# A change to a kernel

A Trainium2 kernel in raw Bass. Each change is traced through the code before it is run; then its result is given, and at the end why.

## The inputs

From the reference program:

~~~python
D_MODEL = 1024
BATCH = 1
SEQ = 1024
DEPTH = 2
SSM_HEADS = 16
SSM_HEAD_DIM = 64
SSM_INNER = SSM_HEADS * SSM_HEAD_DIM
SSM_GROUPS = 2
SSM_STATE = 128
SSM_CONV = 5
SSM_CHUNK = 128
SSM_XBC = SSM_INNER + 2 * SSM_GROUPS * SSM_STATE
POOL_WIDTH = D_MODEL
POOL_WINDOWS = (2, 4, 8, 16)
POOL_GROUP = POOL_WIDTH // len(POOL_WINDOWS)
EVEN_IN = SSM_INNER + SSM_XBC + 2 * SSM_HEADS + POOL_WIDTH
EVEN_MIX = SSM_INNER + POOL_WIDTH
ATT_HEADS = 8
ATT_HEAD_DIM = 64
ATT_BLOCK = 128
REL_BUCKETS = 32
REL_MAX_DIST = 128
FF = 2816
FF_CONV = 3
EPS = 1e-6
N_EVEN = (DEPTH + 1) // 2
N_ODD = DEPTH // 2
kernel_name = 'hybrid_ssd_pool_diffattn_encoder'
~~~

The reference program's inputs, by name, type and shape:

~~~text
x: float32 [1, 1024, 1024]
c: float32 [1, 1024]
norm_g: float32 [2, 4, 1024]
w_ada: float32 [2, 1024, 6144]
b_ada: float32 [2, 6144]
e_w_in: float32 [1, 1024, 3616]
e_conv_w: float32 [1, 5, 1536]
e_conv_b: float32 [1, 1536]
e_dt_bias: float32 [1, 2, 16]
e_a_log: float32 [1, 2, 16]
e_d_skip: float32 [1, 16]
e_ssm_norm: float32 [1, 1024]
e_pool_w: float32 [1, 4, 256, 256]
e_pool_scale: float32 [1, 1024]
e_w_out: float32 [1, 2048, 1024]
o_w_qkv: float32 [1, 1024, 3072]
o_lam_q1: float32 [1, 64]
o_lam_k1: float32 [1, 64]
o_lam_q2: float32 [1, 64]
o_lam_k2: float32 [1, 64]
o_subln: float32 [1, 128]
o_w_o: float32 [1, 1024, 1024]
rel_table: float32 [32, 8]
f_w_up: float32 [2, 1024, 5632]
f_conv_w: float32 [2, 3, 2816]
f_conv_b: float32 [2, 2816]
f_w_down: float32 [2, 2816, 1024]
~~~

## The kernel

This version passes the check below. Parts that the changes do not touch are left out, as marked.

~~~python
from contextlib import ExitStack
import numpy as np
import concourse.bass as bass
from concourse import mybir
P = 128
SEQ = 1024
D = 1024
KT = D // P
CH = SEQ // P
HALF = 512
SSM_HEADS, SSM_HEAD_DIM, SSM_GROUPS, SSM_STATE = 16, 64, 2, 128
HPG = SSM_HEADS // SSM_GROUPS
# ... lines 13 to 28 left out
U_DT, U_U, U_XS, U_Z = 0, 1, 9, 21
U_OUTB, U_OUTA = 29, 37
U_FFN0, U_ATT, U_WO, U_FFN1 = 45, 111, 135, 143
U_END = 209
ADA_START, ADA_XS, ADA_Z, ADA_END = 8, 24, 34, 48
ADA_PE, ADA_POOL, ADA_DVE = (0, 1, 4), (2, 6), (3, 5, 7)
ADA_IN_XS = (1, 1, 1, 1, 1, 0, 1, 1, 1, 1, 1, 0)
def build(nc, io, out):
    ctx = ExitStack()
    with ctx:
        base = (nc.sbuf_base + 31) // 32 * 32
        KB = 1024
        def at(name, kb, shape, dt=F32):
            return nc.alloc_sbuf_tensor_at(name, shape, dt, offset=base + int(kb * KB))
        def sem(name):
            return ctx.enter_context(nc.semaphore(name))
        X = at("x_res", 0, [P, KT, SEQ])
        Hh = at("h_hi", 32, [P, KT, SEQ], F32R)
        Hl = at("h_lo", 64, [P, KT, SEQ], F32R)
# ... lines 48 to 51 left out
        AR = 120
# ... lines 53 to 55 left out
        O = at("mix_out", AR + 49, [P, KT, SEQ])
# ... lines 57 to 61 left out
        xbc = at("xbc_T", AR, [P, 12, SEQ])
# ... lines 63 to 75 left out
        MS = AR + 82
        ident = at("ident", MS, [P, P])
        ones = at("ones", MS + 0.5, [P, P])
        par = at("params", MS + 1, [P, 4, P])
        mods = at("mods", MS + 3, [P, 96])
# ... lines 81 to 87 left out
        ada_r = [at("ada_part0", AR + 80.25, [P, 256]), at("ada_part1", MS + 4.25, [P, 256])]
        nlam = at("neg_lam", MS + 3.9375, [P, 8])
        NR = ADA_END - ADA_START
        pick = at("pick_row", MS + 5.25, [P, 2 * NR - 1])
# ... lines 92 to 95 left out
        pG = ctx.enter_context(nc.psum_tensor("psum_gemm", [P, 2, 1024], F32))
        pM = ctx.enter_context(nc.psum_tensor("psum_misc", [P, 2, 1024], F32))
        def scratch(name, shape):
            return nc.dram_tensor(name, shape, F32, kind="Internal").ap()
        z_dram = scratch("z_scratch", [KT, P, SEQ])
        yp_dram = scratch("yp_scratch", [KT, P, SEQ])
        acc_dram = scratch("acc_scratch", [KT, P, SEQ])
        o_dram = scratch("o_scratch", [ATT_HEADS, P, SEQ])
# ... lines 104 to 110 stand in the diff
        s_atl, s_lam, s_f, s_fc, s_fs = (sem("att_tables_loaded"), sem("lambda_steps"), sem("bias_rows_done"),
                                                  sem("bias_rows_copied"), sem("bias_saved"))
# ... lines 113 to 143 left out
        def load_unit(sp, u0, i, src):
            s, nk = u0 % 2, src.shape[1]
            if u0 >= 2:
                sp.wait_ge(s_lo, u0 - 1 + 2 * i)
            sp.dma_start(w_raw[:, s, :].rearrange("p (k c) -> p k c", k=nk), src).then_inc(s_loaded[s], 16)
        def split_hi(act, u0, i=0):
            s = u0 % 2
            act.wait_ge(s_loaded[s], 16 * (u0 // 2 + 1) + 16 * i)
            if u0 >= 2:
                act.wait_ge(s_used, u0 - 1 + 2 * i)
            act.activation(w_hi[:, s], w_raw[:, s], ACT.Copy).then_inc(s_hi, 1)
        def split_lo(dve, u0, i=0):
            s = u0 % 2
            dve.wait_ge(s_hi, u0 + 1 + 2 * i)
            dve.tensor_tensor(w_lo[:, s], w_raw[:, s], w_hi[:, s].bitcast(F32), ALU.subtract).then_inc(s_lo, 1)
        def gemm_tile(pe, u0, ps, nk=KT, cw=P, m=0, rh=None, rl=None, k_wait=None, ks=None):
            s = u0 % 2
            for k in ks or range(nk):
                if k_wait:
                    k_wait(k)
                wh = w_hi[:, s, k * cw + m * P:k * cw + m * P + P]
                wl = w_lo[:, s, k * cw + m * P:k * cw + m * P + P]
                for n in range(2):
                    o, c = ps[:, n * HALF:(n + 1) * HALF], slice(n * HALF, (n + 1) * HALF)
                    pe.matmul(o, wh, rh[:, k, c], start=(k == 0), stop=False)
                    pe.matmul(o, wh, rl[:, k, c], start=False, stop=False)
                for n in range(2):
                    o, c = ps[:, n * HALF:(n + 1) * HALF], slice(n * HALF, (n + 1) * HALF)
                    last = pe.matmul(o, wl, rh[:, k, c], start=False, stop=(k == nk - 1))
            return last
        phases = {}
        def barrier(eng, who):
            phases[who] = phases.get(who, 0) + 1
            eng.drain().then_inc(s_phase, 1)
            eng.wait_ge(s_phase, 4 * phases[who])
# ... lines 179 to 201 left out
        def sums_pe(pe, tile, first=True, last=True):
            for c in range(CH):
                mm = pe.matmul(pM[:, 1, c:c + 1], tile[:, c * P:(c + 1) * P], ones[:, 0:1],
# ... lines 205 to 228 left out
        def shift_pe(pe, e, u, x):
            s = (u + x) % 2
            pe.wait_ge(s_lo, u + x + 1)
            for w in (w_hi, w_lo):
                for k in range(KT):
                    mm = pe.matmul(pG[:, 0, 2 * x:2 * x + 2], w[:, s, k * P:(k + 1) * P],
# ... lines 235 to 243 left out
        def unnormed_pe(pe, e, dst):
            n = e // 2 - 1
            pe.wait_ge(s_wf, 32 * (n + 1))
            def unit(k, x):
                for h in range(2):
                    c = slice(h * HALF, (h + 1) * HALF)
                    mm = pe.matmul(dst(x)[:, c], w_f[:, x, k * P:(k + 1) * P], Hf[:, k, c], start=(k == 0), stop=(k == KT - 1))
# ... lines 251 to 267 left out
        def residual(who, eng, e, g, a=None, u=None):
# ... lines 269 to 302 left out
        def norm(who, eng, e, src, a, b, between=None, after_first=None):
# ... lines 304 to 447 left out
        def sp_program(sp):
# ... lines 449 to 469 left out
            for n in range(2):
                sp.dma_start(xin[:, :, n * HALF:(n + 1) * HALF],
                             io["x"][0].rearrange("(c p) d -> p c d", p=P)[:, :, n * HALF:(n + 1) * HALF]
# ... lines 473 to 486 left out
            for u in range(0, U_OUTB):
                if u + 3 < U_OUTB:
                    load_unit(sp, u + 3, 0, unit_src(w_in, 0, 8, in_cols(u + 3), P))
                elif u + 3 < U_OUTB + 2:
# ... lines 491 to 496 stand in the diff
                with sp.Fori(0, n // 2) as i:
                    for s in range(2):
                        load_unit(sp, u0 + s, i, src(2 * i + s))
            pairs(U_OUTB + 2, 6, lambda j: unit_src(w_out, 8, 8, (j + 2) * P, P))
# ... lines 501 to 503 left out
            for v in range(3 * ATT_HEADS):
                if v == 2:
                    load_first(sp, 4, U_ATT, [unit_src(wq, 0, 8, c * P, P) for c in (8, 0)])
                if v == 4:
                    sp.wait_ge(s_resV, res_v(4, KT - 1))
                    sp.dma_start(x_dram.rearrange("k p s -> p k s"), X[:]).then_inc(s_xsp, 16)
                h, j = v // 3, v % 3
# ... lines 511 to 517 stand in the diff
            ffn_stream(sp, 1, U_FFN1)
        def ffn_stream(sp, layer, u0):
# ... lines 520 to 532 left out
            with sp.Fori(0, 4) as i:
                for j in range(12):
                    u = u0 + 18 + j
                    s = u % 2
                    sp.wait_ge(s_lo, u - 1 + 12 * i)
# ... lines 538 to 543 left out
        def setup_pool(pool):
            pool.memset(ident[:], 0.0).then_inc(s_ident, 1)
# ... lines 546 to 551 left out
            pool.memset(pick[:, NR - 1:NR], 1.0).then_inc(s_ident, 1)
# ... lines 553 to 754 left out
        def inproj_dve(dve):
# ... lines 756 to 765 left out
            for j in range(8):
# ... lines 767 to 780 left out
                dve.scalar_tensor_tensor(pg[:, s], w[:, s, 8:8 + SEQ], 1.0 / POOL_WINDOWS[g],
                                         up[:, s, 8:8 + SEQ], ALU.mult, ALU.subtract).then_inc(s_pg, 1)
                for b in ada_of(u)[1 if j >= 4 else 2:]:
                    ada_dve(dve, b)
            for j in range(12):
# ... lines 786 to 788 left out
                for k in range(1, 5):
                    if k > 1:
                        dve.wait_ge(s_cch, 3 * j + k - 1)
                    dve.scalar_tensor_tensor(ca[:, s], cp[:, s, k:k + SEQ], par[:, 1, P_CW + k * 12 + j:P_CW + k * 12 + j + 1],
                                             ca[:, s], ALU.mult, ALU.add).then_inc(s_cch if k < 4 else s_conv, 1)
# ... lines 794 to 800 left out
            dve.tensor_copy(ada_r[1][0:NR, :], pM[0:NR, 1, 512:768]).then_inc(s_mods, 1)
        def inproj_pool(pool):
# ... lines 803 to 823 left out
            for j in range(8):
                u = U_Z + j
                pool.wait_ge(s_evin[u % 2], u // 2 + 1)
                pool.dma_start(z_dram[j], cp[:, j % 2, 0:SEQ]).then_inc(s_zs[j % 2], 16)
# ... lines 828 to 831 left out
        def yp_save(pool, n):
            for m in range(2):
                pool.wait_ge(s_ype, 4 * n + 2 * m + 2)
                pool.dma_start(yp_dram[2 * (3 - n) + m], (ca, tb)[n == 3][:, m, 0:SEQ]).then_inc(s_dts if n == 3 else s_yps[m], 16)
        s_ypl = [sem("o_loaded_first"), sem("o_loaded_rest")]
        LOAD_A = 3
        def load_tiles(pool, dst, dram, n=KT):
# ... lines 839 to 854 stand in the diff
                gemm_tile(pe, u0 + s, pG[:, s], rh=Hh, rl=Hl, k_wait=k_wait if i is first else None
                          ).then_inc(s_used, 1)
            first = 0
            body(first, 0)
            body(first, 1)
            with pe.Fori(1, 4) as i:
# ... lines 861 to 888 stand in the diff
                for h in range(2):
                    if (l, h) != (0, 0):
                        scale_coef(dve, l, h)
                    gate_coef(dve, l, h)
            def shift(n):
                o = SHIFTS[n][0] * 48 + SHIFTS[n][1] * 8
                return mods[:, o:o + 8]
            for n in range(len(SHIFTS)):
                dve.tensor_copy(bhl[:, n, :, 0], shift(n)).then_inc(s_small, 1)
# ... lines 898 to 912 stand in the diff
        mask = at("mask", AR + 65, [P, 2, P])
        maskR = at("mask_r", AR + 66, [P, 2, P], F32R)
# ... lines 915 to 924 left out
        offE = at("off_decay", AR + 79, [P, CH, 32])
# ... lines 926 to 928 left out
        aS = at("a_S", 72, [P, CH, 32])
        csS = at("cs_S", 73, [P, CH, 32])
# ... lines 931 to 941 stand in the diff
        s_sp, s_spe, s_cs2, s_csc = (sem("softplus_steps"), sem("softplus_exp"),
                                                  sem("cumsum_done"), sem("cumsum_copied"))
# ... lines 944 to 948 left out
        s_xw, s_Sp, s_st, s_off, s_tmp, s_yacc = ([sem("xw0"), sem("xw1")], [sem("S0"), sem("S1")],
# ... lines 950 to 952 left out
        s_yt, s_yz = sem("y_transposed"), sem("y_gated")
# ... lines 954 to 956 left out
        def ssd1_pool(pool):
# ... lines 958 to 981 left out
            pool.tensor_copy(identR[:], ident[:]).then_inc(s_sc, 1)
# ... lines 983 to 985 left out
        def ssd1_pe(pe):
# ... lines 987 to 1013 left out
            for g in range(2):
                for c in range(CH):
                    cc = slice(c * P, (c + 1) * P)
                    last = pe.matmul(pM[:, g, cc], xbc[:, 8 + g, cc], xbc[:, 10 + g, cc], start=True, stop=True)
                last.then_inc(s_bt, 1)
            pe.wait_ge(s_csc, 2)
            for c in range(CH):
                last = pe.transpose(pG[0:32, 1, c * P:(c + 1) * P], csS[:, c], ident[:])
            last.then_inc(s_cs2, 1)
# ... lines 1023 to 1028 stand in the diff
                    act.activation(sp_[:, 2], sp_[:, 1], ACT.Exp, scale=-1.0).then_inc(s_spe, 1)
                    act.activation(alog[:], alog[:], ACT.Exp).then_inc(s_spe, 1)
            act.wait_ge(s_csc, 7)
            act.activation(offE[:], arg[:, 0], ACT.Exp).then_inc(s_ex, 1)
            act.activation(w0[:], arg[:, 1], ACT.Exp).then_inc(s_ex, 1)
            act.activation(dec[:], totS[:], ACT.Exp).then_inc(s_ex, 1)
            for g in range(2):
                act.wait_ge(s_bt, g + 3)
                act.activation(Gm[:, g], pM[:, g], ACT.Copy)
            act.wait_ge(s_cs2, 2)
            act.activation(T2[0:32, :], pG[0:32, 1], ACT.Copy).then_inc(s_T2h, 1)
        def ssd1_dve(dve):
# ... lines 1041 to 1067 left out
            for h in range(2):
                dve.tensor_copy(BS[:, 4 * h:4 * h + 4].rearrange("p c n -> p (c n)"), pM[:, h]).then_inc(s_bc, 1)
# ... lines 1070 to 1078 left out
            dve.tensor_tensor(arg[:, 0, :, b], totS[:, :, b], csS[:, :, b], ALU.subtract).then_inc(s_csc, 1)
            dve.tensor_tensor(arg[:, 1, :, f], totS[:, :, f], csS[:, :, f], ALU.subtract).then_inc(s_csc, 1)
# ... lines 1081 to 1086 left out
            dve.tensor_tensor(T2[32:64, :], pG[0:32, 1], T2[0:32, :].bitcast(F32), ALU.subtract).then_inc(s_T2l, 1)
# ... lines 1088 to 1114 left out
        def diag_act(act):
            for h in range(SSM_HEADS):
                for d in range(2):
# ... lines 1118 to 1120 left out
                    for c in range(CH):
                        last = act.activation(E_[:, h % 2, d, c * P:(c + 1) * P], pG[:, d, c * P:(c + 1) * P], ACT.Exp,
                                              bias=csb[:, c, 16 * d + h:16 * d + h + 1])
                    last.then_inc(s_exp, 1)
        def by_chunk(ap):
            return ap.rearrange("p (c q) -> p c q", c=CH)
# ... lines 1127 to 1132 stand in the diff
            for h in range(SSM_HEADS):
                pool.wait_ge(s_exp, 2 * h + 1)
                e = by_chunk(E_[:, h % 2, 0])
                pool.tensor_tensor(e, e, dt_of(0, h), ALU.mult).then_inc(s_xd, 1)
        def diag_dve(dve):
            def evac(h):
                dve.wait_ge(s_y, h + 1)
                ps = pM[:, (h % 4) // 2, (h % 2) * HALF:(h % 2) * HALF + HALF].rearrange("p (c q) -> p c q", c=CH)
                dve.scalar_tensor_tensor(yS[:, :, h * 64:(h + 1) * 64], xS[:, :, h * 64:(h + 1) * 64],
                                         dskip[:, h:h + 1], ps, ALU.mult, ALU.add).then_inc(s_yev, 1)
            for h in range(SSM_HEADS):
                dve.wait_ge(s_exp, 2 * h + 2)
                e = by_chunk(E_[:, h % 2, 1])
# ... lines 1146 to 1150 left out
                dve.tensor_tensor(E_[:, h % 2, 1], E_[:, h % 2, 1], E_[:, h % 2, 0], ALU.add).then_inc(s_sum, 1)
# ... lines 1152 to 1154 left out
                dve.tensor_tensor(W_[:, h % 4], E_[:, h % 2, 1], Gm[:, h // HPG], ALU.mult).then_inc(s_M, 1)
            for h in range(SSM_HEADS - 4, SSM_HEADS):
                evac(h)
        def heads_of(t, c, d):
# ... lines 1159 to 1182 stand in the diff
                c = t if d == 0 else CH - 1 - t
                pool.wait_ge(s_tmp[d], t)
                if n[0]:
# ... lines 1186 to 1191 stand in the diff
                    if t >= 1:
                        pool.wait_ge(s_Sp[d], t)
                    pool.tensor_tensor(as_heads(xw[:, d]), as_heads(xS[:, c]), heads_of(wS, c, d), ALU.mult
# ... lines 1195 to 1211 stand in the diff
                        dve.tensor_tensor(as_heads(st[:, d]), as_heads(st[:, d]), heads_of(dec, c, d), ALU.mult
# ... lines 1213 to 1224 stand in the diff
            for j in range(KT):
                if j >= 2:
                    pe.wait_ge(s_yz, j - 1)
                for c in range(CH):
                    last = pe.transpose(pG[:, j % 2, c * P:(c + 1) * P], yS[:, c, j * P:(j + 1) * P], ident[:])
# ... lines 1230 to 1232 left out
        def gate_dve(dve):
            for j in range(KT):
# ... lines 1235 to 1241 stand in the diff
        acc_in = at("acc_in", AR, [P, KT, SEQ])
# ... lines 1243 to 1248 stand in the diff
                act.wait_ge(s_eva, j + 1)
            o_squares_act(act, 2, ready)
        def outa_dve(dve):
            dve.wait_ge(s_acl, 16)
            for j in range(8):
                dve.wait_ge(s_used, U_OUTA + j + 1)
                dve.tensor_tensor(O[:, j], pG[:, j % 2], acc_in[:, j], ALU.add).then_inc(s_eva, 1)
                split_lo(dve, U_OUTA + j + 2)
                if j:
                    o_square_dve(dve, 2, j)
        def outa_pool(pool):
            pool.dma_start(acc_in[:], acc_dram.rearrange("k p s -> p k s")).then_inc(s_acl, 16)
        act_h = at("ffn_act_hi", AR, [P, 4, SEQ], F32R)
        act_l = at("ffn_act_lo", AR + 16, [P, 4, SEQ], F32R)
        gp = at("gate_in", AR + 32, [P, SEQ + 2])
        gc = at("gate_act", AR + 36.25, [P, SEQ])
        s_gev, s_vev, s_dev = sem("gate_evacuated"), sem("gated"), [sem("down_evacuated0"), sem("down_evacuated1")]
# ... lines 1266 to 1273 left out
        def ffn_pe(pe, L, u0):
            def up(t, uu, i):
                n = 22 * L + t
                pe.wait_ge(s_lo, uu + 1 + 12 * i)
                pe.wait_ge(s_gev, n + 1 + 4 * i)
                gemm_tile(pe, uu, pG[:, 0], rh=Hh, rl=Hl).then_inc(s_used, 1)
                pe.wait_ge(s_lo, uu + 2 + 12 * i)
                pe.wait_ge(s_vev, n + 1 + 4 * i)
                gemm_tile(pe, uu + 1, pG[:, 1], rh=Hh, rl=Hl).then_inc(s_used, 1)
            def down(j, uu, i, nk, cw, base_t, base_up):
                nm = cw // P
                pe.wait_ge(s_lo, uu + 1 + 12 * i)
                for m in range(nm):
                    t = j * nm + m
                    pe.wait_ge(s_dev[t % 2], 24 * L + (base_t + t) // 2 + 1 + 4 * i)
                    kw = (lambda k: pe.wait_ge(s_al, 22 * L + base_up + k + 1 + 4 * i)) if t == 0 else None
                    last = gemm_tile(pe, uu, pM[:, t % 2], nk, cw, m, act_h, act_l, kw)
                    last.then_inc(s_used if m == nm - 1 else s_dn, 1)
# ... lines 1292 to 1296 left out
            pe.wait_ge(s_lo, u0 + 4)
            ready = normed(pe, 3 + 4 * L)
            for step in range(KT + LAG):
                for x in range(2):
# ... lines 1301 to 1307 left out
                    mm = gemm_tile(pe, u0 + 2 + x, pG[:, x], rh=Hh, rl=Hl, ks=(k,))
                    if k == KT - 1:
                        mm.then_inc(s_used, 1)
# ... lines 1311 to 1321 left out
        def ffn_next_act(act, u, i=0):
            s = u % 2
            act.wait_ge(s_loaded[s], 16 * (u // 2 + 1) + 96 * i)
            act.wait_ge(s_used, u - 1 + 12 * i)
            act.activation(w_hi[:, s], w_raw[:, s], ACT.Copy).then_inc(s_hi, 1)
# ... lines 1327 to 1329 left out
        def ffn_first_act(act, L, u0):
            act.wait_ge(s_init, 8 + 2 * (L + 1))
            act.wait_ge(s_pair, KT * (2 * L + 1))
            act.activation(gp[:, 1:1 + SEQ], pG[:, 0], ACT.Copy).then_inc(s_gev, 1)
            act.activation(v_raw[:], pG[:, 1], ACT.Copy).then_inc(s_raw, 1)
# ... lines 1335 to 1388 left out
        def ffn_dve(dve, L, u0):
            def up(t, slot, uu, i, first=False):
# ... lines 1391 to 1402 left out
                dve.tensor_scalar(gc[:], gp[:, 0:SEQ], cw[:, ds(P_FCW + t + 4 * i, 1)],
                                  par[:, 2, ds(P_FCB + n + 4 * i, 1)], ALU.mult, ALU.add).then_inc(s_fch, 1)
                dve.wait_ge(s_fch, 2 * n + 1 + 8 * i)
                dve.scalar_tensor_tensor(gc[:], gp[:, 1:1 + SEQ], cw[:, ds(P_FCW + 22 + t + 4 * i, 1)], gc[:],
                                         ALU.mult, ALU.add).then_inc(s_fch, 1)
                dve.wait_ge(s_fch, 2 * n + 2 + 8 * i)
                dve.scalar_tensor_tensor(gc[:], gp[:, 2:2 + SEQ], cw[:, ds(P_FCW + 44 + t + 4 * i, 1)], gc[:],
                                         ALU.mult, ALU.add).then_inc(s_fconv, 1)
# ... lines 1411 to 1415 left out
                if first:
                    dve.scalar_tensor_tensor(gc[:], v_raw[:], c_in[:, 1:2], gc[:], ALU.add, ALU.mult).then_inc(s_vev, 1)
                    ffn_next_dve(dve, u0 + 5)
                else:
                    dve.wait_ge(s_used, uu + 2 + 12 * i)
# ... lines 1421 to 1424 left out
                dve.tensor_tensor(act_l[:, slot], gc[:], act_h[:, slot].bitcast(F32), ALU.subtract).then_inc(s_al, 1)
            def down(j, uu, i, cw, base_t, base_dn, squares=False):
                nm = cw // P
                for m in range(nm):
                    t = j * nm + m
                    if m == nm - 1:
                        dve.wait_ge(s_used, uu + 1 + 12 * i)
                    else:
                        dve.wait_ge(s_dn, 26 * L + base_dn + j * (nm - 1) + m + 1 + 4 * i)
                    if base_dn:
                        dve.wait_ge(s_dev[t % 2], 24 * L + (base_t + t) // 2 + 1 + 4 * i)
                        dve.tensor_tensor(O[:, t], O[:, t], pM[:, t % 2], ALU.add).then_inc(s_dev[t % 2], 1)
                    else:
                        dve.tensor_copy(O[:, t], pM[:, t % 2]).then_inc(s_dev[t % 2], 1)
# ... lines 1439 to 1475 left out
        o_ss = at("o_squares", AR + 80.75, [P, 2, 8])
        o_sd = at("o_std", AR + 80.8125, [P, 2, 8])
# ... lines 1478 to 1485 stand in the diff
        s_strip2 = [sem("strip_loaded0"), sem("strip_loaded1")]
        s_qk, s_add, s_pe, s_r, s_a = (sem("scores_done"), sem("bias_added"), sem("probs_done"), sem("ratio_steps"),
# ... lines 1488 to 1510 left out
        def group_done(eng, h, j, n):
            if n == 0:
                eng.wait_ge(s_half, 3 * h + j - 1)
            else:
                eng.wait_ge(s_used, U_ATT + 3 * h + j + 1)
        def mms_pe(pe, h, j, n, i0, i1):
# ... lines 1517 to 1519 left out
            for i in range(i0, i1):
                k, x = i // 3, i % 3
                w = (w_hi, w_hi, w_lo)[x][:, s, k * P:(k + 1) * P]
                mm = pe.matmul(ps, w, (Hh, Hl, Hh)[x][:, k, c], start=(i == 0), stop=(i == 23))
            if i1 == 24:
                mm.then_inc(s_half if n == 0 else s_used, 1)
# ... lines 1526 to 1531 left out
        def att_first_act(act):
            act.wait_ge(s_pair, 2 * KT)
            for j in range(2):
                act.activation(t_kq[j][:], pG[:, 1 - j], ACT.Copy, scale=(1.0, -ATT_DH ** -0.5)[j]).then_inc(s_raw, 1)
        def att_first_dve(dve):
            for j in range(2):
                dve.wait_ge(s_raw, 1 + j + 1)
                dve.tensor_tensor(t_kq[j][:], t_kq[j][:], pM[:, 1], ALU.mult).then_inc(s_small, 1)
# ... lines 1540 to 1544 left out
        def att_pe(pe):
# ... lines 1546 to 1548 left out
            def piece(lo, hi):
                while lo < hi:
# ... lines 1551 to 1553 left out
                    if i0 == 0:
                        if n == 0:
                            pe.wait_ge(s_lo, U_ATT + 3 * h + j + 1)
# ... lines 1557 to 1564 left out
            def scores(g):
# ... lines 1566 to 1572 left out
                for n in range(2):
                    for x, (q, k) in enumerate(((qh, kh), (ql, kh), (qh, kl))):
                        for m in range(2):
                            r = slice(64 * m, 64 * m + 64)
                            mm = pe.matmul(pM[:, m, n * HALF:(n + 1) * HALF], q[r, b * P:(b + 1) * P],
# ... lines 1578 to 1580 left out
            def step(src, done, reader, value):
                if last_T[0]:
                    pe.wait_ge(*last_T[0])
                for c in range(CH):
                    mm = pe.transpose(pG[:, 1, c * P:(c + 1) * P], src(c), ident[:])
                mm.then_inc(done, 1)
                last_T[0] = (reader, value)
            def av(g):
# ... lines 1589 to 1594 left out
                for c in range(CH):
                    pe.matmul(o, aT[:, i, 0, c], v_hl[:, h % 2, c], start=(c == 0), stop=False, skip_group_check=True)
                    mm = pe.matmul(o[:, 0:P], aT[:, i, 1, c], v_hl[:, h % 2, c, 0], start=False, stop=(c == CH - 1),
# ... lines 1598 to 1605 left out
            pe.wait_ge(s_lo, U_ATT + 3)
# ... lines 1607 to 1632 left out
        def att_act(act):
# ... lines 1634 to 1638 left out
            def v_copy(h, n):
# ... lines 1640 to 1644 left out
                act.activation(v_t[:, n * HALF:(n + 1) * HALF], bank(h, 2, n), ACT.Copy).then_inc(s_vt, 1)
            def next_w(u):
                act.wait_ge(s_used, u - 1)
# ... lines 1648 to 1655 left out
            def a_hi(g):
# ... lines 1657 to 1659 left out
                act.activation(aT[:, g % 2, 0], pG[:, 1].rearrange("p (c q) -> p c q", c=CH), ACT.Copy).then_inc(s_aTh, 1)
            def o_part(g):
# ... lines 1662 to 1665 left out
                act.activation(o_p[:, i], pG[:, 0, 256 * i + P:256 * i + 2 * P], ACT.Copy, scale=inv[:, g % 8, 0:1]
# ... lines 1667 to 1672 left out
                act.wait_ge(s_osq, CH * (h + 1))
                act.activation(o_sd[:, h % 2], o_ss[:, h % 2], ACT.Sqrt, bias=eps[:, 0:1], scale=1.0 / P).then_inc(s_osd, 1)
# ... lines 1675 to 1681 stand in the diff
                act.wait_ge(s_oT, h + 1)
                act.activation(v_t[:], pG[:, 1], ACT.Copy, scale=nlam[:, 4:5]).then_inc(s_oe, 1)
# ... lines 1684 to 1692 left out
            for g in range(-1, NB):
# ... lines 1694 to 1698 left out
                elif e:
# ... lines 1700 to 1720 left out
        def o_hi(act, k):
            act.wait_ge(s_ord[k == 6], 16)
            act.activation(Hh[:, k], o_raw[:, k], ACT.Copy).then_inc(s_oh, 1)
        def att_dve(dve):
            def kq_lo(h, j, n):
# ... lines 1726 to 1728 left out
                dve.scalar_tensor_tensor(qk[h % 2][i + 1][:, c], bank(h, j, n), (1.0, -ATT_DH ** -0.5)[j],
                                         qk[h % 2][i][:, c].bitcast(F32), ALU.mult, ALU.subtract).then_inc(s_kql, 1)
# ... lines 1731 to 1808 left out
        def att_pool(pool):
# ... lines 1810 to 1817 left out
            for h in range(ATT_HEADS):
# ... lines 1819 to 1828 left out
                if h == 5:
                    pool.wait_ge(s_used, U_WO)
# ... lines 1831 to 1835 left out
        LAST = ATT_HEADS - 1
        def wo_pe(pe):
            pe.wait_ge(s_add, 2 * NB)
            def unit(j, ks):
                if ks[0] == 0:
                    pe.wait_ge(s_lo, U_WO + j + 1)
                    if j >= 2:
                        pe.wait_ge(s_eva, 8 + j - 1)
                return gemm_tile(pe, U_WO + j, pM[:, j % 2], rh=Hh, rl=Hl, ks=ks,
                                 k_wait=(lambda k: pe.wait_ge(s_ol, KT + k + 1)) if j == 0 else None)
# ... lines 1846 to 1848 left out
            for c in range(CH):
                mm = pe.transpose(pG[:, 1, c * P:(c + 1) * P], o_t[:, LAST % 2, c], ident[:])
            mm.then_inc(s_oT, 1)
            unit(0, range(LAST, KT)).then_inc(s_used, 1)
            for j in range(1, 8):
                unit(j, range(KT)).then_inc(s_used, 1)
        def wo_act(act):
            act.wait_ge(s_oT, ATT_HEADS)
            act.activation(Hh[:, LAST], pG[:, 1], ACT.Copy, scale=nlam[:, 4:5]).then_inc(s_oh, 1)
            def ready(j):
                act.wait_ge(s_used, U_WO + j + 1)
# ... lines 1860 to 1862 left out
        def wo_dve(dve):
            dve.wait_ge(s_oh, 2 * KT)
            dve.scalar_tensor_tensor(Hl[:, LAST], pG[:, 1], nlam[:, 4:5], Hh[:, LAST].bitcast(F32), ALU.mult, ALU.subtract
                                     ).then_inc(s_ol, 1)
            for j in range(8):
                dve.wait_ge(s_used, U_WO + j + 1)
                dve.tensor_copy(O[:, j], pM[:, j % 2]).then_inc(s_eva, 1)
# ... lines 1870 to 1882 left out
        def out_act(act):
            for j in range(KT):
                act.wait_ge(s_xT, KT + j + 1)
                act.activation(ost[:, :, j * P:(j + 1) * P], pG[:, j % 2].rearrange("p (c q) -> p c q", c=CH), ACT.Copy
# ... lines 1887 to 1893 left out
        def program(who, e):
            def do(fs):
                if fs.get(who):
                    fs[who](e)
            do(dict(pool=setup_pool, pe=setup_pe, act=setup_act, dve=setup_dve))
            norm(who, e, 0, X, a_of(0), mod_of(0, 0),
# ... lines 1900 to 1919 stand in the diff
            norm(who, e, 3, X, a_of(2), mod_of(0, 3),
                 after_first=dict(act=lambda e: ffn_first_act(e, 0, U_FFN0)).get(who))
            do(dict(pe=lambda e: ffn_pe(e, 0, U_FFN0), act=lambda e: ffn_act(e, 0, U_FFN0),
                    dve=lambda e: ffn_dve(e, 0, U_FFN0)))
            residual(who, e, 4, lambda k: coef[:, 3, k:k + 1], a_of(4), U_ATT)
            do(dict(pe=att_first_pe))
            do(dict(act=att_early_act, dve=att_early_dve))
            norm(who, e, 5, X, a_of(4), mod_of(1, 0), after_first=dict(act=att_first_act, dve=att_first_dve).get(who))
# ... lines 1928 to 1934 stand in the diff
            do(dict(pe=lambda e: ffn_first_pe(e, 1, U_FFN1)))
            do(dict(act=lambda e: ffn_early_act(e, 1, U_FFN1), dve=lambda e: ffn_first_dve(e, 1, U_FFN1)))
            norm(who, e, 7, X, a_of(6), mod_of(1, 3),
                 after_first=dict(act=lambda e: ffn_first_act(e, 1, U_FFN1)).get(who))
            do(dict(pe=lambda e: ffn_pe(e, 1, U_FFN1), act=lambda e: ffn_act(e, 1, U_FFN1),
                    dve=lambda e: ffn_dve(e, 1, U_FFN1)))
            residual(who, e, 8, lambda k: coef[:, 7, k:k + 1])
            do(dict(pe=out_pe, act=out_act))
# ... lines 1943 to 1988 left out
~~~

## The check

Each version is built for the chip and then run in the instruction-level simulator with its race detector on. The run must end, and the outputs must be finite and agree with the reference within bounds. A version can fail by a data race, a semaphore race, a deadlock, NaN or inf, wrong values, a read of memory that it has not written, or a refusal by the build. The simulator fills memory that was never written with NaN and refuses most reads of bytes that still belong to an earlier tile.

## Change 1, to the kernel above

~~~diff
--- before.py
+++ after.py
@@ -104,7 +104,10 @@
         dt_dram = scratch("dt_scratch", [32, SEQ])
         f_dram = scratch("bias_scratch", [ATT_HEADS, 2048])
         skew_dram = scratch("skew_scratch", [ATT_HEADS, P, STRIP])
+        x_dram = scratch("x_scratch", [KT, P, SEQ])
         s_phase = sem("phase_done")
+        s_xsp = sem("x_moved")
+        X_OUT, X_BACK = 32, 48
         s_loaded = [sem("w_loaded0"), sem("w_loaded1")]
         s_hi, s_lo, s_used = sem("w_hi_done"), sem("w_lo_done"), sem("w_used")
         s_par, s_xin = sem("params_loaded"), [sem("x_loaded0"), sem("x_loaded1")]
@@ -491,6 +494,9 @@
                     load_unit(sp, u + 3, 0, unit_src(w_out, 8, 8, (u + 3 - U_OUTB) * P, P))
                 for b in ada_of(u + 1) if u + 1 < U_OUTB else ():
                     ada_load(sp, b)
+                if U_XS <= u + 1 < U_Z and not ADA_IN_XS[u + 1 - U_XS]:
+                    q = (u + 1 - U_XS) // 6 * 4
+                    sp.dma_start(x_dram[q:q + 4].rearrange("k p s -> p k s"), X[:, q:q + 4]).then_inc(s_xsp, 16)
             stream_rest(sp)
         def stream_rest(sp):
             def pairs(u0, n, src):
@@ -511,7 +517,7 @@
                 load_unit(sp, U_ATT + v, 0, unit_src(wq, 0, 8, (h + 8 * (1, 0, 2)[j]) * P, P))
             for j in range(8):
                 if j == 4:
-                    sp.wait_ge(s_xsp, 16)
+                    sp.wait_ge(s_xsp, X_BACK + 16)
                     sp.wait_ge(s_ol, 2 * KT)
                     sp.dma_start(X[:], x_dram.rearrange("k p s -> p k s")).then_inc(s_xsp, 16)
                 load_unit(sp, U_WO + j, 0, unit_src(io["o_w_o"][0], 0, 8, j * P, P))
@@ -839,16 +845,7 @@
             for part, (k0, k1) in enumerate(((0, LOAD_A), (LOAD_A, n))):
                 pool.dma_start(dst[:, k0:k1], dram[k0:k1].rearrange("k p s -> p k s")).then_inc(s_ypl[part], 16)
         s_oh, s_ol = sem("split_hi_done"), sem("split_lo_done")
-        s_evb, s_accs = sem("outb_evacuated"), [sem("acc_saved0"), sem("acc_saved1")]
-        def split_O_act(act, n):
-            for k in range(KT):
-                if k in (0, LOAD_A):
-                    act.wait_ge(s_ypl[k > 0], 16 * (n + 1))
-                act.activation(Hh[:, k], O[:, k], ACT.Copy).then_inc(s_oh, 1)
-        def split_O_dve(dve, n):
-            for k in range(KT):
-                dve.wait_ge(s_oh, KT * n + k + 1)
-                dve.tensor_tensor(Hl[:, k], O[:, k], Hh[:, k].bitcast(F32), ALU.subtract).then_inc(s_ol, 1)
+        s_evb, s_accs = sem("outb_evacuated"), sem("acc_saved")
         def gemm8_pe(pe, u0, ev, k_wait=None):
             def body(i, s):
                 pe.wait_ge(s_lo, u0 + s + 1 + 2 * i)
@@ -861,28 +858,15 @@
                 for s in range(2):
                     pe.wait_ge(ev, s - 1 + 2 * i)
                     body(i, s)
-        def outb_pe(pe):
-            gemm8_pe(pe, U_OUTB, s_evb, lambda k: pe.wait_ge(s_ol, k + 1))
+        def mods_pe(pe):
             pe.wait_ge(s_mods, 2)
             for m in range(2):
-                mm = pe.transpose(pM[:, 0, m * NR:(m + 1) * NR], ada_r[1][0:NR, m * P:(m + 1) * P], ident[0:NR, 0:NR])
+                mm = pe.transpose(pM[:, 1, m * NR:(m + 1) * NR], ada_r[1][0:NR, m * P:(m + 1) * P], ident[0:NR, 0:NR])
             mm.then_inc(s_red, 1)
-        def outb_act(act):
-            split_O_act(act, 0)
-            act.wait_ge(s_ol, KT)
-            for j in range(8):
-                act.wait_ge(s_used, U_OUTB + j + 1)
-                if j >= 2:
-                    act.wait_ge(s_accs[j % 2], 16 * (j // 2))
-                act.activation(O[:, j % 2], pG[:, j % 2], ACT.Copy).then_inc(s_evb, 1)
-                split_hi(act, U_OUTB + j + 2)
-        def outb_dve(dve):
-            split_O_dve(dve, 0)
-            for j in range(8):
-                split_lo(dve, U_OUTB + j + 2)
+        def mods_dve(dve):
             dve.wait_ge(s_red, ADA_END + 1)
             for m in range(2):
-                dve.tensor_tensor(mods[:, 16:96].rearrange("p (r m) -> p r m", m=2)[:, :, m], pM[:, 0, m * NR:(m + 1) * NR],
+                dve.tensor_tensor(mods[:, 16:96].rearrange("p (r m) -> p r m", m=2)[:, :, m], pM[:, 1, m * NR:(m + 1) * NR],
                                   par[:, 0, 16:96].rearrange("p (r m) -> p r m", m=2)[:, :, m], ALU.add).then_inc(s_mods, 1)
             dve.wait_ge(s_mods, 4)
             for l in range(2):
@@ -898,15 +882,8 @@
             dve.wait_ge(s_small, 8 + len(SHIFTS))
             for n in range(len(SHIFTS)):
                 dve.tensor_tensor(bhl[:, n, :, 1], shift(n), bhl[:, n, :, 0].bitcast(F32), ALU.subtract).then_inc(s_small, 1)
-        def outb_pool(pool):
-            load_tiles(pool, O, yp_dram)
-            for j in range(8):
-                pool.wait_ge(s_evb, j + 1)
-                pool.dma_start(acc_dram[j], O[:, j % 2]).then_inc(s_accs[j % 2], 16)
-            for s in range(2):
-                pool.wait_ge(s_accs[s], 64)
-        xS = at("x_S", 32, [P, CH, 1024])
-        yS = at("y_S", 64, [P, CH, 1024])
+        xS = at("x_S", 0, [P, CH, 1024])
+        yS = at("y_S", AR, [P, CH, 1024])
         BS = at("B_S", AR + 48, [P, CH, 256])
         Gm = at("G_scores", AR + 56, [P, 2, SEQ])
         tri = at("tri", AR + 64, [P, 2, P])
@@ -931,11 +908,14 @@
         totS = at("tot_S", 74, [P, CH, 32])
         arg = at("exp_args", 75, [P, 2, CH, 32])
         w0 = at("w0", 77, [P, CH, 32])
-        E_ = at("decays", AR, [P, 2, 2, SEQ])
-        W_ = at("chunk_weights", AR + 16, [P, 4, SEQ])
-        xw = at("x_w", AR, [P, 2, 1024])
-        tmp = at("off_tmp", AR + 8, [P, 2, 1024])
-        st = at("state", AR + 16, [P, 2, 1024])
+        E_ = at("decays", 32, [P, 2, 2, SEQ])
+        W_ = at("chunk_weights", 48, [P, 4, SEQ])
+        xw = at("x_w", AR + 32, [P, 2, 1024])
+        tmp = at("off_tmp", AR + 56, [P, 2, 1024])
+        st = at("state", AR + 68, [P, 2, 1024])
+        yp_in = at("yp_in", 64, [P, KT, SEQ])
+        zT = at("z_T", 0, [P, KT, SEQ])
+        acc_o = at("acc_out", AR + 64, [P, SEQ])
         s_sdl, s_sc = sem("ssd_loaded"), sem("ssd_consts")
         s_xst, s_xsc = [sem("xs_T0"), sem("xs_T1")], [sem("xs_copied0"), sem("xs_copied1")]
         s_bt, s_bc = sem("B_transposed"), sem("B_copied")
@@ -1023,6 +1003,8 @@
         def ssd1_act(act):
             for c in range(CH):
                 act.wait_ge(s_xst[c % 2], c // 2 + 1)
+                if c == 0:
+                    act.wait_ge(s_xsp, X_OUT)
                 act.activation(xS[:, c], pG[:, c % 2], ACT.Copy).then_inc(s_xsc[c % 2], 1)
                 if c == 4:
                     act.wait_ge(s_sp, 2)
@@ -1127,6 +1109,7 @@
         def dt_of(d, h):
             return dtS[:, :, 16 * d + h:16 * d + h + 1].to_broadcast([P, CH, P])
         def diag_pool(pool):
+            load_tiles(pool, yp_in, yp_dram)
             pool.wait_ge(s_fs, 16)
             skew = bass.AP(tensor=f_dram.tensor, offset=P - 1, ap=[[2048, ATT_HEADS], [-1, P], [1, STRIP]])
             pool.dma_start(skew_dram, skew).then_inc(s_fs, 16)
@@ -1159,24 +1142,54 @@
             return t[:, c, 16 * d:16 * d + 16].rearrange("p (h o) -> p h o", o=1).to_broadcast([P, 16, 64])
         def as_heads(ap):
             return ap.rearrange("p (h q) -> p h q", h=16)
+        def outb_ps(j):
+            return (pM, pG)[j % 2][:, 1]
         def off_pe(pe):
+            def outb_half(j, part):
+                u = U_OUTB + j
+                if part == 0:
+                    pe.wait_ge(s_lo, u + 1)
+                    if j >= 2:
+                        pe.wait_ge(s_evb, j - 1)
+                kw = (lambda k: pe.wait_ge(s_ol, k + 1)) if j == 0 else None
+                mm = gemm_tile(pe, u, outb_ps(j), rh=Hh, rl=Hl, ks=range(4 * part, 4 * part + 4), k_wait=kw)
+                if part == 1:
+                    mm.then_inc(s_used, 1)
             for t in range(CH):
                 for d in range(2):
                     c = t if d == 0 else CH - 1 - t
                     if t >= 1:
                         pe.wait_ge(s_st[d], t)
-                        if t >= 2:
-                            pe.wait_ge(s_tmp[d], t - 1)
+                        if d:
+                            pe.wait_ge(s_tmp[0], t)
+                        elif t >= 2:
+                            pe.wait_ge(s_tmp[1], t - 1)
                         for g in range(2):
-                            last = pe.matmul(pM[:, d, g * HALF:(g + 1) * HALF], xbc[:, 10 + g, c * P:(c + 1) * P],
+                            last = pe.matmul(pM[:, 0, g * HALF:(g + 1) * HALF], xbc[:, 10 + g, c * P:(c + 1) * P],
                                              st[:, d, g * HALF:(g + 1) * HALF], start=True, stop=True)
                         last.then_inc(s_off[d], 1)
                     if t < CH - 1:
                         pe.wait_ge(s_xw[d], t + 1)
+                        if d:
+                            pe.wait_ge(s_st[0], t + 1)
+                        elif t:
+                            pe.wait_ge(s_st[1], t)
                         for g in range(2):
-                            last = pe.matmul(pG[:, d, g * HALF:(g + 1) * HALF], BS[:, c, g * P:(g + 1) * P],
+                            last = pe.matmul(pG[:, 0, g * HALF:(g + 1) * HALF], BS[:, c, g * P:(g + 1) * P],
                                              xw[:, d, g * HALF:(g + 1) * HALF], start=True, stop=True)
                         last.then_inc(s_Sp[d], 1)
+                    outb_half(t, d)
+        def off_act(act):
+            for k in range(KT):
+                if k in (0, LOAD_A):
+                    act.wait_ge(s_ypl[k > 0], 16)
+                act.activation(Hh[:, k], yp_in[:, k], ACT.Copy).then_inc(s_oh, 1)
+            for j in range(8):
+                act.wait_ge(s_used, U_OUTB + j + 1)
+                split_hi(act, U_OUTB + j + 2)
+                if j:
+                    act.wait_ge(s_accs, 16 * j)
+                act.activation(acc_o[:], outb_ps(j), ACT.Copy).then_inc(s_evb, 1)
         def off_pool(pool):
             n = [0]
             def acc(t, d):
@@ -1186,6 +1199,9 @@
                     pool.wait_ge(s_yacc, n[0])
                 pool.tensor_tensor(yS[:, c], yS[:, c], tmp[:, d], ALU.add).then_inc(s_yacc, 1)
                 n[0] += 1
+            def acc_save(j):
+                pool.wait_ge(s_evb, j + 1)
+                pool.dma_start(acc_dram[j], acc_o[:]).then_inc(s_accs, 16)
             for t in range(CH - 1):
                 for d in range(2):
                     c = t if d == 0 else CH - 1 - t
@@ -1195,17 +1211,30 @@
                                        ).then_inc(s_xw[d], 1)
                     if t >= 1:
                         acc(t, d)
+                if t >= 1:
+                    acc_save(t - 1)
+            pool.wait_ge(s_xw[0], CH - 1)
+            pool.wait_ge(s_xw[1], CH - 1)
+            load_tiles(pool, zT, z_dram)
+            acc_save(CH - 2)
             for d in range(2):
                 acc(CH - 1, d)
+            acc_save(CH - 1)
+            pool.wait_ge(s_accs, 128)
         def off_dve(dve):
+            for k in range(KT):
+                dve.wait_ge(s_oh, k + 1)
+                dve.tensor_tensor(Hl[:, k], yp_in[:, k], Hh[:, k].bitcast(F32), ALU.subtract).then_inc(s_ol, 1)
             for t in range(CH):
                 for d in range(2):
                     c = t if d == 0 else CH - 1 - t
+                    if d and t:
+                        split_lo(dve, U_OUTB + t + 1)
                     if t >= 1:
                         dve.wait_ge(s_off[d], t)
                         if t >= 2:
                             dve.wait_ge(s_yacc, 2 * (t - 2) + d + 1)
-                        dve.tensor_tensor(as_heads(tmp[:, d]), as_heads(pM[:, d]), heads_of(offE, c, d), ALU.mult
+                        dve.tensor_tensor(as_heads(tmp[:, d]), as_heads(pM[:, 0]), heads_of(offE, c, d), ALU.mult
                                           ).then_inc(s_tmp[d], 1)
                     if 1 <= t < CH - 1:
                         dve.wait_ge(s_st[d], t)
@@ -1213,12 +1242,11 @@
                                           ).then_inc(s_std2[d], 1)
                         dve.wait_ge(s_std2[d], t)
                         dve.wait_ge(s_Sp[d], t + 1)
-                        dve.tensor_tensor(st[:, d], st[:, d], pG[:, d], ALU.add).then_inc(s_st[d], 1)
+                        dve.tensor_tensor(st[:, d], st[:, d], pG[:, 0], ALU.add).then_inc(s_st[d], 1)
                     elif t == 0:
                         dve.wait_ge(s_Sp[d], 1)
-                        dve.tensor_copy(st[:, d], pG[:, d]).then_inc(s_st[d], 1)
-        def gate_pool(pool):
-            load_tiles(pool, xS, z_dram)
+                        dve.tensor_copy(st[:, d], pG[:, 0]).then_inc(s_st[d], 1)
+            split_lo(dve, U_OUTB + CH + 1)
         def gate_act(act):
             o_squares_act(act, 1, lambda k: act.wait_ge(s_yz, k + 1))
         def gate_pe(pe):
@@ -1235,7 +1263,7 @@
                 if j in (0, LOAD_A):
                     dve.wait_ge(s_ypl[j > 0], 32)
                 dve.wait_ge(s_yt, j + 1)
-                dve.tensor_tensor(O[:, j], pG[:, j % 2], xS[:, j], ALU.mult).then_inc(s_yz, 1)
+                dve.tensor_tensor(O[:, j], pG[:, j % 2], zT[:, j], ALU.mult).then_inc(s_yz, 1)
                 if j >= 2:
                     o_square_dve(dve, 1, j - 1)
             o_square_dve(dve, 1, KT - 1)
@@ -1243,6 +1271,7 @@
         def outa_pe(pe):
             gemm8_pe(pe, U_OUTA, s_eva, normed(pe, 1))
         def outa_act(act):
+            act.dma_start(X[:], x_dram.rearrange("k p s -> p k s")).then_inc(s_xsp, 16)
             def ready(j):
                 act.wait_ge(s_used, U_OUTA + j + 1)
                 split_hi(act, U_OUTA + j + 2)
@@ -1478,8 +1507,6 @@
         o_rs = at("o_rstd", AR + 80.875, [P, 2, 8])
         v_hl = at("v_split", 16, [P, 2, CH, 2, P], F32R)
         o_raw = at("o_raw", 64, [P, KT, SEQ])
-        x_dram = scratch("x_scratch", [KT, P, SEQ])
-        s_xsp = sem("x_moved")
         s_half = sem("qkv_first_half")
         s_kqh, s_kql, s_vt = sem("kq_hi_done"), sem("kq_lo_done"), sem("v_copied")
         s_vT, s_vh, s_vl = sem("v_transposed"), sem("v_hi_done"), sem("v_lo_done")
@@ -1675,7 +1702,7 @@
             def v_hi(h):
                 act.wait_ge(s_vT, h + 1)
                 if h == 0:
-                    act.wait_ge(s_xsp, 16)
+                    act.wait_ge(s_xsp, X_BACK + 16)
                 act.activation(v_hl[:, h % 2, :, 0], pG[:, 1].rearrange("p (c e) -> p c e", c=CH), ACT.Copy
                                ).then_inc(s_vh, 1)
             def o_copy(h):
@@ -1900,20 +1927,20 @@
                  dict(pool=None, pe=ada_first_pe, act=first_split_act, dve=first_mods_dve)[who])
             do(dict(pool=inproj_pool, pe=inproj_pe, act=inproj_act, dve=inproj_dve))
             barrier(e, who)
-            do(dict(pool=outb_pool, pe=outb_pe, act=outb_act, dve=outb_dve))
-            barrier(e, who)
+            do(dict(pe=mods_pe, dve=mods_dve))
             do(dict(pool=ssd1_pool, pe=ssd1_pe, act=ssd1_act, dve=ssd1_dve))
             barrier(e, who)
             do(dict(pool=diag_pool, pe=diag_pe, act=diag_act, dve=diag_dve))
             barrier(e, who)
-            do(dict(pool=off_pool, pe=off_pe, dve=off_dve))
+            do(dict(pool=off_pool, pe=off_pe, act=off_act, dve=off_dve))
             barrier(e, who)
-            do(dict(pool=gate_pool, pe=gate_pe, act=gate_act, dve=gate_dve))
+            do(dict(pe=gate_pe, act=gate_act, dve=gate_dve))
             barrier(e, who)
             norm(who, e, 1, O, lambda k: par[:, 0, P_SSMN + k:P_SSMN + k + 1], None)
             do(dict(pool=outa_pool, pe=outa_pe, act=outa_act, dve=outa_dve))
             if who == "dve":
                 ffn_pads_dve(e, 0)
+                e.wait_ge(s_xsp, X_BACK)
             residual(who, e, 2, lambda k: coef[:, 1, k:k + 1], a_of(2), U_FFN0)
             do(dict(pe=lambda e: ffn_first_pe(e, 0, U_FFN0)))
             do(dict(act=lambda e: ffn_early_act(e, 0, U_FFN0), dve=lambda e: ffn_first_dve(e, 0, U_FFN0)))
@@ -1928,7 +1955,7 @@
             do(dict(pool=att_pool, pe=att_pe, act=att_act, dve=att_dve))
             do(dict(pe=wo_pe, act=wo_act, dve=wo_dve))
             if who == "dve":
-                e.wait_ge(s_xsp, 32)
+                e.wait_ge(s_xsp, X_BACK + 32)
             if who == "dve":
                 ffn_pads_dve(e, 1)
             residual(who, e, 6, lambda k: coef[:, 5, k:k + 1], a_of(6), U_FFN1)
~~~

### Trace

1. Hunks in order.
- `x_dram`, `s_xsp`, `X_OUT, X_BACK = 32, 48` are declared early. SP saves X in two halves during the in-projection.
- The attention waits on `s_xsp` move up by 48.
- `outb_*` disappears. Its `mods` part stays, in `pM[:, 1]` instead of `pM[:, 0]`, without a barrier before ssd1.
- `xS` moves to KB 0, `yS` to AR, `E_`/`W_` to 32/48, and `xw`/`tmp`/`st` to AR+32/56/68. `yp_in` at 64, `zT` at 0 and `acc_o` at AR+64 are new.
- `diag_pool` loads `yp_in`. The off phase gets `outb_half`, `off_act`, `acc_save` and weight splits, with states sharing `pM[:, 0]` and `pG[:, 0]`.
- The z load moves from gate into off. `outa_act` reloads X, and DVE waits `X_BACK` before residual 2.

2. X save. `not ADA_IN_XS[u + 1 - U_XS]` holds at indices 5 and 11, since the tuple's zeros stand there. `5 // 6 * 4 = 0` and `11 // 6 * 4 = 4`, so both halves are saved once, giving 32. Is X complete by then? SP has just passed `sp.wait_ge(s_lo, u0 - 1 ...)` for a unit around 16. Those splits follow `s_used` of GEMMs whose operand is the normed X, so X was written earlier.

3. `s_xsp` values: the saves give 32, the `outa_act` load 48, the attention save 64, the reload 80. The waits are 32, 48, `X_BACK + 16` = 64 and `X_BACK + 32` = 80. Each wait needs every increment issued so far, so a partial count cannot stand in for another transfer. The attention save sits behind `s_resV` of residual 4, which comes after the wait for 48.

4. `xS` over X: `act.wait_ge(s_xsp, X_OUT)` precedes the first copy, so the save has landed. The X reload in `outa_act` overwrites `zT`, whose reader is `gate_dve`; the barrier after gate closes that. The `x_dram` contents are covered by ACT's own earlier wait for 32.

5. mods without a barrier. PE transposes into `pM[:, 1, 0:80]` after `s_mods >= 2`, and DVE reads it. Could ssd1 PE work overwrite that bank before DVE reads? The xs transposes go to `pG`. ACT at `c == 4` waits `s_sp` 2, named "softplus_steps"; if DVE raises it, it comes after `mods_dve` in DVE order. PE transpose c=7 reuses the slot of c=5, which ACT evacuates after that wait. The first ssd1 writes to `pM` are in lines left out, so this is supported but not fully displayed.

6. Memory for diag. `xbc` spans KB 120..168: rows 0-7 are 120..152, B rows 152..160, C rows 160..168. `yS` takes 120..152, whose xs rows served ssd1. `E_` 32..48 and `W_` 48..64 lie clear of `xS` 0..32. In off, `xw` 152..160 covers dead B rows and `xbc[:, 10 + g]` stays intact. `BS` 168..176 stays; `tmp` 176..184 replaces `Gm`; `acc_o` 184..188 covers tri and masks; `st` is 188..196. Names at AR+67..79 are mostly left out, so the last two cannot be fully audited.

7. `yp_in` at 64..96 covers `aS`, `csS`, `totS`, `arg` and `w0`, all ssd1 tables, and the load follows the ssd1 barrier. Is an outstanding DMA reading that range? `load_tiles(pool, yp_in, yp_dram)` stands before `pool.wait_ge(s_fs, 16)`, the completion of the bias save. Formerly `yS` at 64 was written only after pool's `s_xd`, behind that wait. If the bias rows lie in 64..96 and no earlier wait covers the save, the load would race with the save. Their address is left out; this remains an open risk, not a finding.

8. Off, t=0. ACT waits `s_ypl` 16 and fills `Hh` over dead `E_`/`W_`. DVE writes `Hl[:, k]` exactly over `yp_in[:, k]` after `s_oh`, so ACT has read it. The overlap is element for element, not shifted. PE's d=0 state goes to `pG[:, 0]`; `outb_half(0, 0)` waits `s_ol` 1..4. At d=1 it waits `s_st[0] >= 1` before reusing `pG[:, 0]`. `outb_half(0, 1)` then raises `s_used` to 30.

9. t=1: d=0 writes `pM[:, 0]`, unused so far in off. Its state update waits `s_st[1] >= 1`. d=1 waits `s_tmp[0] >= 1` for `pM[:, 0]` and `s_st[0] >= 2` for `pG[:, 0]`; DVE produces both from d=0. At t=4 the waits are `s_tmp[1] >= 3`, `s_st[1] >= 4`, `s_tmp[0] >= 4` and `s_st[0] >= 5`; each counts the preceding reader exactly.

10. `outb_ps` alternates `pM[:, 1]` and `pG[:, 1]`, separate banks from the states. Job j waits `s_evb >= j - 1`, the copy of j-2. A group paused between halves keeps its sums, since `first_mm` clears only its own bank, as the Trainium skill's PSUM page says.

11. Is there a cycle? DVE at t, d=1 waits `s_hi` for U_OUTB+t+1. ACT makes it in iteration t-1 after `s_used` from PE step t-1. ACT's iteration t-2 needs `s_accs` 16(t-2), from pool's `acc_save(t - 3)` at the end of pool step t-2. Pool there needs `s_tmp` t-2, older DVE work. For t=4: PE step 3, pool step 2, DVE step 2; all earlier. PE's weights for job t come from DVE step t-1. No cycle.

12. End. Pool passes `s_xw` 7 on both, so all `xS` reads are complete before `zT` loads. `acc_save(6)` needs ACT iteration 6, reachable after PE step 6. DVE at t=7 waits `s_yacc` 11 and 12, both from pool step 6. `split_lo` covers U_OUTB+2..+8 in the loop and +9 at the end, matching ACT's eight splits. `s_accs` reaches 128, waited before the barrier, so `acc_dram` is complete for outa.

13. `s_ypl`: could the z load meet ACT's wait for 16? The z load follows seven `xw` steps, which need PE past `outb_half(0, 1)` and all eight `s_ol`; ACT's waits are already over. Gate waits 32 for z.

14. Gate reads `yS` at 120..152 and `zT`, and writes `O` at 169..201: disjoint. The squares helper also runs in outa, where `acc_in` lives at AR..AR+32, so its scratch can hardly lie there. `acc_in` is loaded after the gate barrier.

15. Weighing: every printed chain closes and the counts agree. The riskiest new access is the early `yp_in` load, which stands before pool's wait for the bias save; the ssd1 barrier orders the engines' reads, while the save's source address is not printed. Next come the `mods` bank and the `st` region. A pass is forecast, with a data race the main alternative.

Verdict before the run: it passes the check (chance of passing: 66 in 100).

### Result

The version passed the check.

## Why change 1 passed

A near version deadlocked:

~~~text
DeadlockException: Deadlock detected!
simulate(): machine quiescent with 54 timeline(s) still parked — deadlock:
  core 0 I-13198: parked on SemWait { wait: SyncWait { sync_type: semaphore, id: 101, ant_name: Some("x_moved"), wait_mode: sem_ge_imm, wait_value: Some(64), wait_reg: None }, receive_overhead_ns: 8 }
  core 0 I-16594: parked on SemWait { wait: SyncWait { sync_type: semaphore, id: 181, ant_name: Some("B_transposed"), wait_mode: sem_ge_imm, wait_value: Some(1), wait_reg: None }, receive_overhead_ns: 7 }
[cut]
~~~

From that version to this one:

~~~diff
--- before.py
+++ after.py
@@ -108,5 +108,5 @@
         s_phase = sem("phase_done")
         s_xsp = sem("x_moved")
-        X_OUT, X_BACK = 64, 80
+        X_OUT, X_BACK = 32, 48
         s_loaded = [sem("w_loaded0"), sem("w_loaded1")]
         s_hi, s_lo, s_used = sem("w_hi_done"), sem("w_lo_done"), sem("w_used")
@@ -496,6 +496,6 @@
                     ada_load(sp, b)
                 if U_XS <= u + 1 < U_Z and not ADA_IN_XS[u + 1 - U_XS]:
-                    q = (u + 1 - U_XS) // 3 * 2
-                    sp.dma_start(x_dram[q:q + 2].rearrange("k p s -> p k s"), X[:, q:q + 2]).then_inc(s_xsp, 16)
+                    q = (u + 1 - U_XS) // 6 * 4
+                    sp.dma_start(x_dram[q:q + 4].rearrange("k p s -> p k s"), X[:, q:q + 4]).then_inc(s_xsp, 16)
             stream_rest(sp)
         def stream_rest(sp):
@@ -1272,4 +1272,5 @@
             gemm8_pe(pe, U_OUTA, s_eva, normed(pe, 1))
         def outa_act(act):
+            act.dma_start(X[:], x_dram.rearrange("k p s -> p k s")).then_inc(s_xsp, 16)
             def ready(j):
                 act.wait_ge(s_used, U_OUTA + j + 1)
@@ -1287,5 +1288,4 @@
         def outa_pool(pool):
             pool.dma_start(acc_in[:], acc_dram.rearrange("k p s -> p k s")).then_inc(s_acl, 16)
-            pool.dma_start(X[:], x_dram.rearrange("k p s -> p k s")).then_inc(s_xsp, 16)
         act_h = at("ffn_act_hi", AR, [P, 4, SEQ], F32R)
         act_l = at("ffn_act_lo", AR + 16, [P, 4, SEQ], F32R)
~~~

The fragile point is the save of X before `xS` takes KB 0. The guard `act.wait_ge(s_xsp, X_OUT)` must equal what the saves add up to. SP issues one only where `ADA_IN_XS` is 0, at indices 5 and 11: two DMAs of 16, hence 32. `X_OUT` is 32, and `q` is `5 // 6 * 4 = 0` and `11 // 6 * 4 = 4`, so `q:q + 4` covers all eight tiles.

The near version kept the same condition but expected four saves, with `X_OUT, X_BACK = 64, 80` and `// 3 * 2`. Still only two fired, so `x_moved` stopped at 32. The message parks a wait for 64 on it. In that version the other waits on it, written from `X_BACK`, ask for 80, 96 and 112, so the parked one is ACT's `X_OUT` wait. ACT then never copies `xS`; the parked `B_transposed` wait for 1 is likely downstream of that. Its two saves also covered only tiles 2, 3 and 6, 7; the run stopped before `x_dram` was read back.

The rule comes from the code and the message: a wait above the sum of all increments that can precede it never ends. Later counts agree: reload 48, attention save 64, reload 80. The simulator pass settles nothing about the chip.

The trace in hindsight. The forecast was right. Steps 2 and 3 decided it: zeros at 5 and 11, `q` 0 and 4, total 32, then 48, 64, 80. Those are the counts the near version had wrong. Steps 8 to 12 recount correctly, for example `s_yacc` 11 and 12 at t=7 and `s_accs` 128. Step 5 rested partly on unseen `pM` writes and on what the name `s_sp` suggests, step 6 on unseen tables, step 7 on the unprinted place of the bias rows, and step 14 on a guess about the squares scratch. The pass shows that the checker found no race in these places; it does not show which lines close them.

To carry over. When DMAs are issued under a table-driven condition, list the iterations that fire, then check both that their increments sum to the waited value and that their slices cover the whole tensor.
